# A change to a kernel

A Trainium2 kernel in raw Bass. Each change is traced through the code before it is run; then its result is given, and at the end why.

## The inputs

From the reference program:

~~~python
D_MODEL = 2048
BATCH = 1
SEQ = 512
DEPTH = 1
DEC_BATCH = 8
DEC_SEQ = 8
PAST_LEN = 1024
PAGE_SIZE = 128
HEAD_DIM = 128
POOL_WINDOWS = (2, 4, 8, 16)
POOL_GROUPS = len(POOL_WINDOWS)
POOL_GROUP_WIDTH = D_MODEL // 16
POOL_WIDTH = POOL_GROUPS * POOL_GROUP_WIDTH
POOL_STATE = max(POOL_WINDOWS) - 1
FOX_HEADS = D_MODEL // 256
FOX_WIDTH = FOX_HEADS * HEAD_DIM
MEM_HEADS = 4
MEM_WIDTH = MEM_HEADS * HEAD_DIM
N_MEM = 256
N_BRANCH = 3
IN_COLS = POOL_WIDTH + 3 * FOX_WIDTH + FOX_HEADS + MEM_WIDTH + N_BRANCH * D_MODEL
Q_BLOCK = 128
FORGET_BIAS = 3.0
PEER_HEADS = 8
PEER_N_KEYS = 128
PEER_N_EXPERTS = PEER_N_KEYS * PEER_N_KEYS
PEER_KEY_DIM = 256
PEER_HALF = PEER_KEY_DIM // 2
PEER_TOPK = 16
PEER_BLOCK = 128
RMS_EPS = 1e-6
kernel_name = "pool_fox_mem_peer_hybrid_step"
F32 = jnp.float32
~~~

The reference program's inputs, by name, type and shape:

~~~text
x_prompt: float32 [1, 512, 2048]
x_sample: float32 [8, 8, 2048]
cache_k: float32 [1, 80, 128, 8, 128]
cache_v: float32 [1, 80, 128, 8, 128]
cache_logf: float32 [1, 80, 128, 8]
state_pool: float32 [1, 8, 15, 512]
cache_mem_k: float32 [1, 8, 256, 4, 128]
cache_mem_v: float32 [1, 8, 256, 4, 128]
page_table: int32 [8, 8]
mem_prompt: float32 [1, 256, 2048]
norm_mix_g: float32 [1, 2048]
w_in: float32 [1, 2048, 10248]
b_f: float32 [1, 8]
pool_w: float32 [1, 4, 128, 128]
pool_scale: float32 [1, 512]
mem_norm_g: float32 [1, 2048]
w_mem_k: float32 [1, 2048, 512]
w_mem_v: float32 [1, 2048, 512]
w_up_pool: float32 [1, 512, 2048]
w_up_fox: float32 [1, 1024, 2048]
w_up_mem: float32 [1, 512, 2048]
w_out: float32 [1, 2048, 2048]
norm_ffn_g: float32 [1, 2048]
w_peer_q: float32 [1, 2048, 2048]
peer_subkeys: float32 [1, 8, 2, 128, 128]
peer_u: float32 [1, 16384, 2048]
peer_v: float32 [1, 16384, 2048]
norm_final_g: float32 [2048]
~~~

## The kernel

This version passes the check below. Parts that the changes do not touch are left out, as marked.

~~~python
import numpy as np
from contextlib import ExitStack
import concourse.bass as bass
from concourse import mybir
F32, F32R, I32, U32 = mybir.dt.float32, mybir.dt.float32r, mybir.dt.int32, mybir.dt.uint32
ACT, ALU, AX = mybir.ActivationFunctionType, mybir.AluOpType, mybir.AxisListType
D = 2048
P = 128
KC = D // P
T_P, T_S = 512, 64
T = T_P + T_S
HALF = T // 2
NBLK = 5
ROWS = [128, 128, 128, 128, 64]
DB, DT = 8, 8
FOX, MEM, HD = 8, 4, 128
N_MEM = 256
PAGES, PAGE = 8, 128
N_PHYS = 80
WINDOWS = (2, 4, 8, 16)
STATE = 15
SCALE = float(HD) ** -0.5
# ... lines 23 to 29 left out
GRP = 8
Q0, QM0, K0, V0, U0, F0, NZ = 0, 8, 12, 20, 28, 32, 33
NGATE = 3 * KC
RING = 6
# ... lines 34 to 39 stand in the diff
    def at(name, shape, dtype, offset):
        return nc.alloc_sbuf_tensor_at(name, shape, dtype, offset=BASE + offset)
    live = []
    def sem(name):
        live.append(nc.alloc_semaphore(name=name))
        return live[-1]
# ... lines 46 to 49 left out
    with ctx:
        gates_dram = nc.dram_tensor("gates_scratch", [NGATE, P, T], F32, kind="Internal").ap()
        acts_dram = nc.dram_tensor("activations_scratch", [NTILE, P, ND], F32, kind="Internal").ap()
        x1_dram = nc.dram_tensor("x1_scratch", [3 * P, D], F32, kind="Internal").ap()
        route_dram = nc.dram_tensor("routes_scratch", [N_EXPERTS * ND, 1], F32, kind="Internal").ap()
        ident = at("ident", [P, P], F32, O_IDENT)
        small = at("small", [P, 64], F32, O_SMALL)
# ... lines 57 to 60 left out
        mk_t = at("mk_t", [P, MEM, N_MEM], F32, O_MKT)
        mv_tok = at("mv_tok", [P, 2, MEM * HD], F32, O_MVTOK)
        g_row = at("g_row", [P, D], F32, O_GB)
# ... lines 64 to 80 stand in the diff
                sp.dma_start(raw[:, j, :], w[j * P:(j + 1) * P, :]).then_inc(q["loaded"][j], 16)
            with sp.Fori(1, nj // 4) as i:
                for k in range(4):
                    sp.wait_ge(q["lo"], 4 * i + k - 3)
                    sp.dma_start(raw[:, k, :], w[bass.ds((4 * i + k) * P, P), :]).then_inc(q["loaded"][k], 16)
# ... lines 86 to 88 left out
        def split_hi(act, i, s, q):
            for h in range(2):
                j = 2 * s + h
                act.wait_ge(q["loaded"][j % 4], 16 * (i + j // 4 + 1))
                act.wait_ge(q["mm"], 4 * i + j + 1)
# ... lines 94 to 115 left out
        def multiply_half(pe, par, h, x_hi, x_lo, cols, q, out=None, before=None):
# ... lines 117 to 127 left out
            last.then_inc(q["mm"], 1)
        HALVES = [(0, HALF), (HALF, HALF)]
        def multiply_stripes(pe, n, x_hi, x_lo, cols, q, use=("act", "dve"), between=None):
# ... lines 131 to 139 left out
            pe.sem_inc(q["mm"], q["slots"])
            for u in use:
                pe.sem_inc(q[u], 2)
# ... lines 143 to 151 left out
        def norm_transposed(tag, n_blk, rows, g_in, x_of, load, x_hi, x_lo, stat, xn):
# ... lines 153 to 156 left out
            with nc.Block() as block:
                @block.sync
                def _(sp):
                    sp.dma_start(g_row[:], g_in.rearrange("(o d) -> o d", o=1).to_broadcast([P, D])).then_inc(s_g, 16)
# ... lines 161 to 189 left out
                def _(dve):
                    def norm(b):
                        n = rows[b]
                        dve.wait_ge(s_sq, b + 1)
                        nc.vector.tensor_scalar(ms_[0:n, b:b + 1], ss_[0:n, b:b + 1], 1.0 / D, EPS, ALU.mult,
                                                ALU.add).then_inc(s_ms, 1)
# ... lines 196 to 198 left out
                        nc.vector.scalar_tensor_tensor(out=xn[0:n, b % 2, :], in0=x_of(b), scalar=r_[0:n, b:b + 1],
                                                       in1=g_row[0:n, :], op0=ALU.mult, op1=ALU.mult).then_inc(s_xn, 1)
# ... lines 201 to 233 left out
        q = stream_sems("mem")
        s_vt, s_vo, s_mout = sem("mem_v_transposed"), sem("mem_v_copied"), sem("mem_stored")
        with nc.Block() as block:
# ... lines 237 to 242 left out
            def drain_mem(act, i, s):
                act.wait_ge(q["mm"], 4 * i + 2 * s + 4)
                nc.scalar.activation(mkv_t[:, bass.ds(2 * i + s, 1), :], acc[:, s % 2, 0:1, 0:N_MEM], ACT.Copy).then_inc(q["act"], 1)
# ... lines 246 to 269 left out
        xb = at("xb", [P, 2, D], F32, O_Z)
        xn = at("xn", [P, 2, D], F32, O_Z + 16384)
        norm_transposed("mix", NBLK, ROWS, a["norm_mix_g"], lambda b: xb[0:ROWS[b], b % 2, :],
# ... lines 273 to 282 stand in the diff
        act_z, dve_z = drain_to(z, q1)
        with nc.Block() as block:
# ... lines 285 to 293 left out
            @block.tensor
            def _(pe):
# ... lines 296 to 302 stand in the diff
                load_stripes(sp, a["w_gate"], NGATE, q2)
            @block.gpsimd
# ... lines 305 to 310 stand in the diff
                        pool.dma_start(gates_dram[bass.ds(2 * i + s, 1), :, :].rearrange("o p t -> p (o t)"),
                                       gate_out[:, s, :]).then_inc(s_gst, 16)
# ... lines 313 to 318 stand in the diff
                nc.scalar.activation(gate_out[:, s % 2, :].rearrange("p (b t) -> p b t", b=2), acc[:, s % 2, :, 0:HALF],
                                     ACT.Sigmoid).then_inc(q2["act"], 1)
# ... lines 321 to 327 left out
                    split_lo(dve, i, 1, q2)
            @block.tensor
# ... lines 330 to 343 stand in the diff
        O_K = O_R2 + NBLK * FOX * HD * 4
        PW, SW = 16 + T_P, 24
        ua = at("ua", [P, PW + DB * SW], F32, O_K)
        ub = at("ub", [P, PW + DB * SW], F32, O_K + 2880)
        uc = at("uc", [P, PW + DB * SW], F32, O_K + 5760)
# ... lines 349 to 362 stand in the diff
        s_vtp, s_vtc = sem("v_transposed"), sem("v_copied")
        with nc.Block() as block:
            @block.sync
            def _(sp):
                sp.dma_start(pt[:], a["page_table"]).then_inc(s_pt, 16)
                for dst, name in ((negsel_p[:], "negsel_p"), (negsel_s[:], "negsel_s"), (smask[:], "smask"), (causal[:], "causal"),
                                  (cnt_inv[:], "cnt_inv"), (pool_w[:], "pool_w")):
# ... lines 370 to 380 stand in the diff
                pool.wait_ge(s_st, 16)
                for g in range(4):
                    nc.gpsimd.tensor_copy(st_new[:, g, :, 0:STATE - DT], st_buf[:, g, :, DT:STATE])
                    last = nc.gpsimd.tensor_copy(st_new[:, g, :, STATE - DT:STATE],
                                                 z[:, U0 + g, T_P:T].rearrange("p (b t) -> p b t", b=DB))
                last.then_inc(s_sn, 1)
                pool.wait_ge(s_sn, 1)
                pool.dma_start(a["state_out"], st_new[:]).then_inc(s_lfo, 16)
# ... lines 389 to 395 stand in the diff
            def _(act):
                act.wait_ge(s_fv, 1)
# ... lines 398 to 409 left out
            def _(dve):
# ... lines 411 to 415 left out
                nc.vector.tensor_scalar(lt1[:], z[0:FOX, F0, :], b_f, None, ALU.add).then_inc(s_fv, 1)
# ... lines 417 to 425 left out
                dve.wait_ge(s_pc, 96)
                dve.wait_ge(s_st, 16)
                for g, w in enumerate(WINDOWS):
# ... lines 429 to 435 left out
                    while sh < w:
# ... lines 437 to 439 left out
                        nc.vector.tensor_tensor(dst[:, lo + sh - 1:PW], src[:, lo + sh - 1:PW], src[:, lo - 1:PW - sh], ALU.add)
                        link(nc.vector.tensor_tensor(d3[:, :, lo + sh:SW], s3[:, :, lo + sh:SW], s3[:, :, lo:SW - sh], ALU.add))
# ... lines 442 to 444 left out
                    link(nc.vector.tensor_tensor(t16[:], src[:, 16:32], cnt_inv[:, g, :], ALU.mult))
                    nc.vector.tensor_tensor(pooled[:, 0:16], t16[:], u[:, 0:16], ALU.subtract)
                    nc.vector.scalar_tensor_tensor(out=pooled[:, 16:T_P], in0=src[:, 32:PW], scalar=1.0 / w, in1=u[:, 16:T_P],
                                                   op0=ALU.mult, op1=ALU.subtract)
                    nc.vector.scalar_tensor_tensor(out=pooled[:, T_P:T].rearrange("p (b t) -> p b t", b=DB),
                                                   in0=src[:, PW:].rearrange("p (b c) -> p b c", b=DB)[:, :, 16:SW],
                                                   scalar=1.0 / w, in1=u_s, op0=ALU.mult, op1=ALU.subtract).then_inc(s_pd, 1)
# ... lines 452 to 460 stand in the diff
                    r = ROWS[n // 2]
                    if n >= 2:
# ... lines 463 to 467 left out
                pe.wait_ge(s_pc, 96)
# ... lines 469 to 477 left out
        k_ring = at("k_ring", [P, RING, 1024], F32, O_K)
        v_ring = at("v_ring", [P, RING, 1024], F32, O_Z + V0 * T * 4)
        place = [O_K + RING * 4096]
        def then(name, shape, dtype):
            size = int(np.prod(shape[1:])) * 4
            t_ = at(name, shape, dtype, place[0])
# ... lines 484 to 535 left out
        S = {c: {x: sem(f"att_{w}_{x}") for x in ("logits", "max", "negmax", "exps", "recips", "probs", "weighted", "drained")}
             for c, w in (("p", "prompt"), ("s", "sample"))}
# ... lines 538 to 547 left out
        def source(item, which, eng):
            u, b, k = item
            if u < PAIRS:
                row = (2 * u + b) * PAGES + k
                page = eng.value_load(pt[0:1, row:row + 1], min_val=0, max_val=N_PHYS - 1)
# ... lines 553 to 555 left out
        with nc.Block() as block:
# ... lines 557 to 591 left out
            def _(dve):
                def negmax(c, n):
# ... lines 594 to 605 left out
                    else:
                        dve.sem_inc(q["max"], 1)
                    m = 3 if len(parts) > 1 else 0
                    nc.vector.tensor_scalar(nmax[c][:, n % 2:n % 2 + 1], stat[c][:, n % 2, m:m + 1], -SCALE, None, ALU.mult).then_inc(q["negmax"], 1)
                def normalise(c, n):
# ... lines 611 to 617 left out
                    else:
                        dve.sem_inc(q["recips"], 1)
# ... lines 620 to 622 left out
                    nc.vector.tensor_scalar(w, w, rinv[c][:, n % 2:n % 2 + 1], None, ALU.mult).then_inc(q["probs"], 1)
# ... lines 624 to 700 left out
            def _(pe):
# ... lines 702 to 714 left out
                def keys_item(item):
# ... lines 716 to 724 left out
                    if u >= PAIRS:
# ... lines 726 to 730 left out
                        if done:
                            pe.wait_ge(s_ku, j + 1)
                            pe.sem_inc(S["s"]["logits"], 1)
# ... lines 734 to 772 left out
                def values_item(item):
# ... lines 774 to 783 left out
                    if u >= PAIRS:
# ... lines 785 to 789 left out
                        if done:
                            pe.wait_ge(s_vu, j + 1)
                            pe.sem_inc(S["s"]["weighted"], 1)
# ... lines 793 to 832 left out
        g_in = at("g_in", [P, 2, 3, T], F32, O_GB)
        tmp = at("merge_tmp", [P, T], F32, O_GB + 13824)
        merged = at("merged", [P, T], F32, O_Z + 2 * KC * T * 4)
        s_bh = sem("branches_split")
        with nc.Block() as block:
# ... lines 838 to 841 left out
            @block.vector
            def _(dve):
                for g in range(4):
# ... lines 845 to 851 stand in the diff
        with nc.Block() as block:
            @block.sync
            def _(sp):
                load_stripes(sp, a["w_up"], KC, q3)
# ... lines 856 to 862 left out
            def _(act):
                def drain(i, s):
                    act.wait_ge(s_mrd, 2 * i + s + 1)
                    nc.scalar.activation(m_hi[:, bass.ds(2 * i + s, 1), :], merged[:].rearrange("p (o t) -> p o t", o=1), ACT.Copy).then_inc(s_mh, 1)
                lagged(act, KC, lambda i, s: split_hi(act, i, s, q3), drain)
            @block.vector
            def _(dve):
                def two(t_):
                    return t_.rearrange("p (b t) -> p b t", b=2)
# ... lines 872 to 878 stand in the diff
                    nc.vector.tensor_tensor(two(tmp[:]), tps[:, 0:2, 0:HALF], two(g_in[:, par, 1, :]), ALU.mult).then_inc(s_m1, 1)
                    dve.wait_ge(s_m1, n + 2)
                    nc.vector.tensor_tensor(merged[:], merged[:], tmp[:], ALU.add).then_inc(s_mch, 1)
                    dve.wait_ge(s_mch, n + 1)
                    nc.vector.tensor_tensor(two(tmp[:]), tps[:, 2:4, 0:HALF], two(g_in[:, par, 2, :]), ALU.mult).then_inc(s_m2, 1)
                    dve.wait_ge(s_m2, n + 2)
                    nc.vector.tensor_tensor(merged[:], merged[:], tmp[:], ALU.add).then_inc(s_mrd, 1)
                    dve.wait_ge(s_mh, n + 1)
                    nc.vector.tensor_tensor(m_lo[:, bass.ds(n, 1), :], merged[:].rearrange("p (o t) -> p o t", o=1),
                                            m_hi[:, bass.ds(n, 1), :].bitcast(F32), ALU.subtract).then_inc(s_ml, 1)
# ... lines 889 to 895 stand in the diff
                pe.sem_inc(s_ml, 1)
                def one(i, s):
# ... lines 898 to 907 left out
                    for h in range(2):
                        pe.wait_ge(q3["lo"], 4 * i + 2 * s + h + 1)
                        multiply_half(pe, par, h, bt_hi, bt_lo, HALVES, q3, out=out, before=before)
                with pe.Fori(0, KC // 2) as i:
                    one(i, 0)
                    one(i, 1)
        recycle()
# ... lines 915 to 921 stand in the diff
            def _(sp):
                load_stripes(sp, a["w_out"], KC, q4)
            @block.gpsimd
            def _(pool):
                pool.dma_start(x1[:, 0:4, :], a["x"][0:T_P, :].rearrange("(b p) d -> p b d", p=P)).then_inc(s_xl, 16)
                pool.dma_start(x1[0:T_S, 4, :], a["x"][T_P:T, :]).then_inc(s_xl, 16)
# ... lines 928 to 934 stand in the diff
            @block.vector
            def _(dve):
                def drain(i, s):
                    n, par = 2 * i + s, s % 2
                    dve.wait_ge(s_ot, n + 3)
                    dst = x1[:, 0:4, bass.ds(n * P, P)]
                    nc.vector.tensor_tensor(dst, tps[:, 2 * par, :].rearrange("p (b t) -> p b t", b=4), dst, ALU.add)
                    dst = x1[0:T_S, 4, bass.ds(n * P, P)]
                    nc.vector.tensor_tensor(dst, tps[0:T_S, 2 * par + 1, 0:P], dst, ALU.add).then_inc(s_oa, 1)
                dve.wait_ge(s_xl, 32)
                lagged(dve, KC, lambda i, s: split_lo(dve, i, s, q4), drain)
            @block.tensor
            def _(pe):
                def between(i, s):
                    n, par = 2 * i + s, s % 2
                    pe.wait_ge(q4["act"], n + 3)
# ... lines 951 to 955 left out
                pe.sem_inc(s_ot, 2)
                pe.sem_inc(s_oa, 2)
                multiply_stripes(pe, KC, m_hi, m_lo, HALVES, q4, use=("act",), between=between)
        recycle()
        h_hi = at("h_hi", [P, KC, T], F32R, O_R1)
        h_lo = at("h_lo", [P, KC, T], F32R, O_R2)
# ... lines 962 to 968 stand in the diff
            def _(sp):
                load_stripes(sp, a["w_pq"], 2 * PH, q5)
            @block.scalar
            def _(act):
                lagged(act, 2 * PH, lambda i, s: split_hi(act, i, s, q5), lambda i, s: act_q(act, i, s))
            @block.vector
            def _(dve):
                lagged(dve, 2 * PH, lambda i, s: split_lo(dve, i, s, q5), lambda i, s: dve_q(dve, i, s))
            @block.tensor
            def _(pe):
                multiply_stripes(pe, 2 * PH, h_hi, h_lo, HALVES, q5)
        recycle()
        place = [O_T + 2 * PH * T * 4]
        def then(name, shape, dtype):
            size = int(np.prod(shape[1:])) * 4
            t_ = at(name, shape, dtype, place[0])
            place[0] += (size + 31) // 32 * 32
            return t_
# ... lines 987 to 1013 left out
        with nc.Block() as block:
# ... lines 1015 to 1020 left out
            def _(pool):
# ... lines 1022 to 1027 left out
                for k in range(8):
                    pool.dma_start(cells[k], zero[:].unsqueeze(1).to_broadcast([P, N_EXPERTS * ND // (8 * P * 512), 512])).then_inc(s_z1, 16)
# ... lines 1030 to 1061 left out
            def _(dve):
                def topk(b, par, r):
                    count = [0]
                    def link(ins):
# ... lines 1066 to 1068 left out
                        dve.sem_inc(s_tick, 1)
                    dve.wait_ge(s_qkc, 4 * b + 4)
                    dve.sem_inc(s_tick, 1)
# ... lines 1072 to 1115 left out
                    dve.sem_inc(s_dd, 1)
# ... lines 1117 to 1124 left out
        ring = at("ring", [P, 3, D], F32, O_T)
        hrow = at("h_row", [P, D], F32, O_T + 24576)
# ... lines 1127 to 1132 left out
        eidx_s = at("expert_sample", [P, HC], I32, O_WTS + 768)
        gate_s = at("gate_sample", [P, HC], F32, O_WTS + 1024)
        stage_e = at("expert_stage", [P, 3, 8], I32, O_WTS + 1280)
        stage_r = at("route_stage", [P, 2, 8], I32, O_WTS + 1376)
# ... lines 1137 to 1143 stand in the diff
        s_prep, s_moved, s_hrs, s_hmv, s_used_s = (sem(x) for x in (
            "sample_tables_copied", "sample_tables_moved", "sample_rows_ready", "sample_rows_moved", "u_sample_row_used"))
        s_used, s_stg, s_sct, s_ptick = sem("u_row_used"), sem("indices_staged"), sem("gates_scattered"), sem("route_tick")
        s_dots, s_gel = sem("dots_done"), sem("gelu_done")
        with nc.Block() as block:
            @block.sync
            def _(sp):
                sp.dma_start(g_row[:], a["norm_ffn_g"].rearrange("(o d) -> o d", o=1).to_broadcast([P, D])).then_inc(s_gl2, 16)
                load_stripes(sp, a["w_peer_u"], NTILE, q6)
            @block.gpsimd
            def _(pool):
                pool.sem_inc(s_used, 2)
                pool.sem_inc(s_used_s, 1)
# ... lines 1157 to 1167 left out
                with pool.Fori(0, NEXP // 2) as i:
                    for s in range(2):
# ... lines 1170 to 1172 left out
                        nc.gpsimd.tensor_copy(stage_e[:, s, 0:1], eidx[:, bass.ds(n, 1), 0]).then_inc(s_stg, 1)
                        nc.gpsimd.tensor_copy(stage_r[:, s, 0:NBLK], route[:, bass.ds(n, 1), :].rearrange("p o b -> p (o b)")).then_inc(s_stg, 1)
                        nc.gpsimd.tensor_copy(stage_g[:, s, 0:NBLK], gate[:, bass.ds(n, 1), :].rearrange("p o b -> p (o b)")).then_inc(s_stg, 1)
                        pool.wait_ge(s_stg, 7 * i + 3 * s + 3)
                        pool.sem_inc(s_ptick, 1)
                        for b in range(1, 4):
                            r = ROWS[b]
                            pool.indirect_dma_start(route_dram, bass.IndirectOffsetOnAxis(ap=stage_r[0:r, s, b:b + 1], axis=0),
                                                    stage_g[0:r, s, b:b + 1], None, compute_op=ALU.add).then_inc(s_sct, 16)
                        pool.indirect_dma_start(ring[:, s, :], None, a["peer_u"],
                                                bass.IndirectOffsetOnAxis(ap=stage_e[:, s, 0:1], axis=0)).then_inc(s_gat[s], 16)
                    pool.wait_ge(s_used_s, i + 1)
                    nc.gpsimd.tensor_copy(stage_e[:, 2, 0:1], eidx_s[:, bass.ds(i, 1)]).then_inc(s_stg, 1)
                    pool.wait_ge(s_stg, 7 * i + 7)
                    pool.sem_inc(s_ptick, 1)
                    pool.indirect_dma_start(ring[:, 2, :], None, a["peer_u"],
                                            bass.IndirectOffsetOnAxis(ap=stage_e[:, 2, 0:1], axis=0)).then_inc(s_gat[2], 16)
                pool.wait_ge(s_sct, 48 * NEXP)
            def drain_u(act, i, s):
                act.wait_ge(q6["mm"], 4 * i + 2 * s + 6)
                act.wait_ge(s_st[s], 16 * i)
                nc.scalar.activation(a_out[:, s, :], acc[:, s, 0, 0:ND], ACT.Gelu).then_inc(q6["act"], 1)
                act.wait_ge(q6["act"], 2 * i + s + 3)
                act.dma_start(acts_dram[bass.ds(2 * i + s, 1), :, :].rearrange("o p t -> p (o t)"), a_out[:, s, :]).then_inc(s_st[s], 16)
            @block.scalar
            def _(act):
                lagged(act, NTILE, lambda i, s: split_hi(act, i, s, q6), lambda i, s: drain_u(act, i, s))
# ... lines 1200 to 1204 left out
            def _(dve):
                def dot(i, s):
                    dve.wait_ge(s_gat[s], 16 * i + 16)
                    nc.vector.scalar_tensor_tensor(out=ring[:, s, :], in0=ring[:, s, :], scalar=1.0, in1=hrow[:], op0=ALU.mult,
                                                   op1=ALU.mult, accum_out=dots[:, bass.ds(2 * i + s, 1)]).then_inc(s_used, 1)
                    if s == 1:
                        dve.wait_ge(s_gat[2], 16 * i + 16)
                        nc.vector.scalar_tensor_tensor(out=ring[:, 2, :], in0=ring[:, 2, :], scalar=1.0, in1=hrow_s[:], op0=ALU.mult,
                                                       op1=ALU.mult, accum_out=dots[:, bass.ds(i + NEXP, 1)]).then_inc(s_used_s, 1)
                dve.wait_ge(s_gl2, 16)
                nc.vector.scalar_tensor_tensor(out=hrow[:], in0=x1[:, 0, :], scalar=rstd2[:, 0:1], in1=g_row[:],
                                               op0=ALU.mult, op1=ALU.mult).then_inc(s_hr, 1)
                dve.wait_ge(s_hr, 1)
                nc.vector.scalar_tensor_tensor(out=hrow_s[0:T_S], in0=x1[0:T_S, 4, :], scalar=rstd2[0:T_S, 4:5], in1=g_row[0:T_S],
                                               op0=ALU.mult, op1=ALU.mult).then_inc(s_hrs, 1)
                dve.wait_ge(s_hmv, 16)
                lagged(dve, NTILE, lambda i, s: split_lo(dve, i, s, q6), dot)
                dve.wait_ge(s_used, 2 + NEXP)
                dve.wait_ge(s_used_s, 1 + HC)
                dve.sem_inc(s_dots, NEXP)
                dve.wait_ge(s_gel, 1)
                nc.vector.tensor_tensor(wts[:, 0:NEXP], dots[:, 0:NEXP], gate[:, :, 0], ALU.mult)
                nc.vector.tensor_tensor(wts[:, NEXP:], dots[:, NEXP:], gate_s[:], ALU.mult)
            @block.tensor
            def _(pe):
                multiply_stripes(pe, NTILE, h_hi, h_lo, [(P, ND)], q6, use=("act",))
# ... lines 1231 to 1234 left out
        ring_v = at("ring_v", [P, 3, D], F32, O_R1 + 4 * GRP * ND * 4)
        out_t = at("out_t", [P, KC, ND], F32, O_T)
        O_AG = O_T + KC * ND * 4
# ... lines 1238 to 1244 stand in the diff
        s_gat = [sem(f"v_row_gathered{k}") for k in range(3)]
        s_used_s = sem("v_sample_row_used")
        s_used, s_stg, s_ptick, s_vt2 = sem("v_row_used"), sem("v_index_staged"), sem("v_tick"), sem("v_add_tick")
        with nc.Block() as block:
            @block.sync
            def _(sp):
                w = a["w_peer_v"]
                def load_tile(tile, par):
                    sp.dma_start(ag[:, par, 0, :], acts_dram[bass.ds(tile, 1), :, :].rearrange("o p t -> p (o t)")).then_inc(s_ag[par], 16)
                    sp.dma_start(ag[:, par, 1, :], route_dram.rearrange("(n t) o -> n (t o)", t=ND)[bass.ds(tile * P, P), :]).then_inc(s_ag[par], 16)
                for t_ in range(GRP):
                    if t_ >= 2:
                        sp.wait_ge(s_hm, t_ - 1)
                    load_tile(t_, t_ % 2)
                    if t_ < 4:
                        sp.dma_start(raw[:, t_, :], w[t_ * P:(t_ + 1) * P, :]).then_inc(q7["loaded"][t_], 16)
# ... lines 1261 to 1263 left out
                def halves(i, k):
                    sp.wait_ge(q7["lo"], 4 * i + k - 3)
                    sp.dma_start(raw[:, k, :], w[bass.ds((4 * i + k) * P, P), :]).then_inc(q7["loaded"][k], 16)
# ... lines 1267 to 1277 left out
            def _(pool):
                for k in range(4):
                    nc.gpsimd.memset(out_t[:, 4 * k:4 * k + 4, :], 0.0).then_inc(s_clr, 1)
                pool.sem_inc(s_used, 2)
                pool.sem_inc(s_used_s, 1)
                pool.sem_inc(s_hl, 2)
                def product(tile, par, loads):
                    pool.wait_ge(s_ag[par], 32 * loads)
                    pool.wait_ge(s_hl, tile + 1)
                    nc.gpsimd.tensor_tensor(hf[:, par, :], ag[:, par, 0, :], ag[:, par, 1, :], ALU.mult).then_inc(s_hm, 1)
                for t_ in range(GRP):
                    product(t_, t_ % 2, t_ // 2 + 1)
                def rows(i, build):
                    for s in range(2):
# ... lines 1292 to 1295 left out
                        nc.gpsimd.tensor_copy(stage_e[:, s, 0:1], eidx[:, bass.ds(n, 1), 0]).then_inc(s_stg, 1)
                        pool.wait_ge(s_stg, 3 * i + s + 1)
                        pool.sem_inc(s_ptick, 1)
                        pool.indirect_dma_start(ring_v[:, s, :], None, a["peer_v"],
                                                bass.IndirectOffsetOnAxis(ap=stage_e[:, s, 0:1], axis=0)).then_inc(s_gat[s], 16)
                    pool.wait_ge(s_used_s, i + 1)
                    nc.gpsimd.tensor_copy(stage_e[:, 2, 0:1], eidx_s[:, bass.ds(i, 1)]).then_inc(s_stg, 1)
                    pool.wait_ge(s_stg, 3 * i + 3)
                    pool.sem_inc(s_ptick, 1)
                    pool.indirect_dma_start(ring_v[:, 2, :], None, a["peer_v"],
                                            bass.IndirectOffsetOnAxis(ap=stage_e[:, 2, 0:1], axis=0)).then_inc(s_gat[2], 16)
# ... lines 1307 to 1335 left out
            def _(act):
                for t_ in range(GRP):
                    round_tile(act, t_, t_ % 2, t_hi[:, t_:t_ + 1, :])
                def before(i, s, par, j, build, first):
                    if build:
                        act.wait_ge(q7["mm"], 4 * first + 4)
# ... lines 1342 to 1344 left out
            def _(dve):
# ... lines 1346 to 1351 left out
                def after(i, s, par, j, build):
# ... lines 1353 to 1358 left out
                    nc.vector.scalar_tensor_tensor(out=x1[:, 0, :], in0=ring_v[:, s, :], scalar=w, in1=x1[:, 0, :],
                                                   op0=ALU.mult, op1=ALU.add).then_inc(s_used, 1)
                    if s == 1:
# ... lines 1362 to 1364 left out
                        nc.vector.scalar_tensor_tensor(out=x1[:, 4, :], in0=ring_v[:, 2, :], scalar=w, in1=x1[:, 4, :],
                                                       op0=ALU.mult, op1=ALU.add).then_inc(s_used_s, 1)
                    for h in range(2):
                        dve.wait_ge(q7["mm"], 4 * i + 2 * s + h + 5)
                        dst = out_t[:, bass.ds(4 * j + 2 * s + h, 1), :] if not isinstance(j, int) else out_t[:, 4 * j + 2 * s + h:4 * j + 2 * s + h + 1, :]
                        nc.vector.tensor_tensor(dst, acc[:, s, h:h + 1, 0:ND], dst, ALU.add).then_inc(q7["dve"], 1)
                sweep(dve, lambda *_: None, lambda i, s: split_lo(dve, i, s, q7), after)
            @block.tensor
            def _(pe):
                pe.sem_inc(q7["mm"], 4)
                pe.sem_inc(q7["dve"], 4)
                with pe.Fori(0, NG // 2) as gg:
                    for par in range(2):
                        with pe.Fori(0, GRP // 2) as j:
                            for s, h in ((0, 0), (0, 1), (1, 0), (1, 1)):
                                n = 2 * KC * gg + KC * par + 4 * j + 2 * s + h
                                pe.wait_ge(q7["lo"], n + 1)
                                pe.wait_ge(q7["dve"], n + 1)
                                pe.wait_ge(s_hl, 2 * GRP * gg + GRP * par + GRP + 1)
                                for c in range(GRP):
# ... lines 1385 to 1387 left out
                                    t_ = GRP * par + c
# ... lines 1389 to 1391 left out
                                last.then_inc(q7["mm"], 1)
# ... lines 1393 to 1403 left out
        with nc.Block() as block:
            @block.sync
            def _(sp):
                sp.dma_start(g_fin[:], a["norm_final_g"].rearrange("(o d) -> o d", o=1).to_broadcast([P, D])).then_inc(s_gf, 16)
# ... lines 1408 to 1437 left out
            def _(dve):
                def add(n):
# ... lines 1440 to 1442 left out
                    for g in range(4):
# ... lines 1444 to 1449 left out
                        nc.vector.tensor_tensor(dst, src, dst, ALU.add).then_inc(s_fadd, 1)
                def mean(n):
# ... lines 1452 to 1454 left out
                    nc.vector.tensor_scalar(fin[0:r, 1, b:b + 1], fin[0:r, 0, b:b + 1], 1.0 / D, EPS, ALU.mult, ALU.add).then_inc(s_fms, 1)
                def norm(n):
# ... lines 1457 to 1463 left out
                    nc.vector.scalar_tensor_tensor(out=y[0:r, n % 2, :], in0=x1[0:r, b, :], scalar=fin[0:r, 2, b:b + 1], in1=g_fin[0:r],
                                                   op0=ALU.mult, op1=ALU.mult).then_inc(s_fy, 1)
# ... lines 1466 to 1479 left out
def _expert_stripes(v):
    return np.ascontiguousarray(v.reshape(NTILE // GRP, GRP, P, KC, P).transpose(0, 3, 2, 1, 4)).reshape(NTILE // GRP * KC * P, GRP * P)
def _constants():
    ident = np.eye(P, dtype=np.float32)
    negsel_p = np.zeros((FOX, FOX, P), np.float32)
    negsel_s = np.zeros((DB, FOX, DB, FOX, DT), np.float32)
# ... lines 1486 to 1489 left out
    smask = np.full((FOX, DT, DB, DB, DT), NEG, np.float32)
    for b in range(DB):
        for t in range(DT):
            smask[:, t, b, b, 0:t + 1] = 0.0
    causal = np.where(np.arange(P)[None, :] <= np.arange(P)[:, None], 0.0, NEG).astype(np.float32)
    cnt = np.array([[1.0 / min(t + 1, w) for t in range(16)] for w in WINDOWS], np.float32)
    return {
        "ident": ident, "negsel_p": negsel_p, "negsel_s": negsel_s.reshape(DB * FOX, DB, FOX * DT),
# ... lines 1498 to 1503 stand in the diff
    import concourse.bacc as bacc
    from concourse.bass_utils import run_bass_kernel_spmd
    g = {k: np.asarray(v) for k, v in inputs.items()}
# ... lines 1507 to 1510 left out
    for name, n in (("u", pw), ("q", fw), ("k", fw), ("v", fw), ("f", FOX), ("qm", mw), ("g", 3 * D)):
        cols[name] = w_in[:, o:o + n]
        o += n
    w_z = np.concatenate([cols["q"], cols["qm"], cols["k"], cols["v"], cols["u"], cols["f"], np.zeros((D, P - FOX), np.float32)], axis=1)
    w_gate = cols["g"].reshape(D, 3, KC, P).transpose(0, 2, 1, 3).reshape(D, 3 * D)
    arrays = {
        "x": np.concatenate([g["x_prompt"].reshape(T_P, D), g["x_sample"].reshape(T_S, D)]),
        "mem_prompt": g["mem_prompt"].reshape(N_MEM, D),
        "w_z": _half_stripes(w_z), "w_gate": _half_stripes(w_gate),
        "w_mem": _half_stripes(np.concatenate([g["w_mem_k"][0], g["w_mem_v"][0]], axis=1)),
        "w_up": _half_stripes(np.concatenate([g["w_up_pool"][0], g["w_up_fox"][0], g["w_up_mem"][0]], axis=0)),
# ... lines 1522 to 1563 left out
~~~

## The check

Each version is built for the chip and then run in the instruction-level simulator with its race detector on. The run must end, and the outputs must be finite and agree with the reference within bounds. A version can fail by a data race, a semaphore race, a deadlock, NaN or inf, wrong values, a read of memory that it has not written, or a refusal by the build. The simulator fills memory that was never written with NaN and refuses most reads of bytes that still belong to an earlier tile.

## Change 1, to the kernel above

~~~diff
--- before.py
+++ after.py
@@ -34,6 +34,7 @@
 BASE = 16512
 O_IDENT, O_SMALL, O_MKT, O_MVTOK, O_GB, O_ATT, O_Z, O_R1 = 0, 512, 1536, 5632, 9728, 17920, 27168, 103200
 O_X1 = O_ATT
+O_CAUS, O_LF, O_CP, O_CS, O_CNT = O_ATT, O_ATT + 512, O_ATT + 2816, O_ATT + 4864, O_ATT + 8992
 O_R2, O_W = O_R1 + KC * T * 4, O_R1 + 2 * KC * T * 4
 def build(nc, a):
     ctx = ExitStack()
@@ -64,17 +65,17 @@
         raw = at("w_raw", [P, 4, 1024], F32, O_W)
         w_hi = at("w_hi", [P, 2, 1024], F32R, O_W + 16384)
         w_lo = at("w_lo", [P, 2, 1024], F32R, O_W + 24576)
-        x_hi_slots = at("w_hi_more", [P, 2, 1024], F32R, O_X1 + D * 4)
-        x_lo_slots = at("w_lo_more", [P, 2, 1024], F32R, O_X1 + 2 * D * 4)
+        def more_slots(tag, hi_at, lo_at):
+            return at(f"w_hi_{tag}", [P, 2, 1024], F32R, hi_at), at(f"w_lo_{tag}", [P, 2, 1024], F32R, lo_at)
         acc = ctx.enter_context(nc.psum_tensor("acc", [P, 2, 2, 512], F32))
         tps = ctx.enter_context(nc.psum_tensor("tps", [P, 4, 512], F32))
-        def stream_sems(tag, slots=2):
+        def stream_sems(tag, more=None):
             return dict(loaded=[sem(f"{tag}_w_loaded{k}") for k in range(4)], hi=sem(f"{tag}_hi_ready"),
                         lo=sem(f"{tag}_lo_ready"), mm=sem(f"{tag}_half_done"),
-                        act=sem(f"{tag}_act_drained"), dve=sem(f"{tag}_dve_drained"), slots=slots)
+                        act=sem(f"{tag}_act_drained"), dve=sem(f"{tag}_dve_drained"), more=more, slots=4 if more else 2)
         def slot(q, j):
             k = j % q["slots"]
-            return (w_hi[:, k, :], w_lo[:, k, :]) if k < 2 else (x_hi_slots[:, k - 2, :], x_lo_slots[:, k - 2, :])
+            return (w_hi[:, k, :], w_lo[:, k, :]) if k < 2 else tuple(t_[:, k - 2, :] for t_ in q["more"])
         def load_stripes(sp, w, n, q):
             nj = 2 * n
             for j in range(4):
@@ -273,10 +274,10 @@
                         lambda b: a["x"][b * P:b * P + ROWS[b], :], x_hi, x_lo, (ss, ms, rstd), xn)
         def drain_to(dst_t, q):
             def by_act(act, i, s):
-                act.wait_ge(q["mm"], 4 * i + 2 * s + 4)
+                act.wait_ge(q["mm"], 4 * i + 2 * s + 2 + q["slots"])
                 nc.scalar.activation(dst_t[:, bass.ds(2 * i + s, 1), 0:HALF], acc[:, s % 2, 0, 0:HALF], ACT.Copy).then_inc(q["act"], 1)
             def by_dve(dve, i, s):
-                dve.wait_ge(q["mm"], 4 * i + 2 * s + 4)
+                dve.wait_ge(q["mm"], 4 * i + 2 * s + 2 + q["slots"])
                 nc.vector.tensor_copy(dst_t[:, bass.ds(2 * i + s, 1), HALF:T], acc[:, s % 2, 1, 0:HALF]).then_inc(q["dve"], 1)
             return by_act, by_dve
         q1 = stream_sems("proj")
@@ -296,7 +297,11 @@
                 multiply_stripes(pe, NZ, x_hi, x_lo, HALVES, q1)
         gate_out = at("gate_out", [P, 2, T], F32, O_GB)
         q2 = stream_sems("gate")
+        c_s = at("c_s", [DB * FOX, PAGES * PAGE + DT], F32, O_CS)
+        pages = at("pages", [DB * FOX, PAGES], I32, O_SMALL + 768)
+        head_row = at("head_of_row", [DB * FOX, 8], F32, O_SMALL + 800)
         s_gfree, s_gst, s_zst = sem("gate_buffer_free"), sem("gate_stored"), sem("z_stored")
+        s_pgl, s_pgi, s_lfg = sem("pages_loaded"), sem("page_rows"), sem("past_logf_gathered")
         with nc.Block() as block:
             @block.sync
             def _(sp):
@@ -305,6 +310,16 @@
             def _(pool):
                 pool.sem_inc(s_gfree, 2)
                 pool.dma_start(a["z_out"], z[:, K0:F0, :]).then_inc(s_zst, 16)
+                by_sample = a["page_table"].rearrange("o (b j) -> b (o j)", b=DB)
+                for b in range(DB):
+                    pool.dma_start(pages[b * FOX:(b + 1) * FOX, :], by_sample[b:b + 1, :].to_broadcast([FOX, PAGES])).then_inc(s_pgl, 16)
+                pool.dma_start(head_row[:], a["head_row"]).then_inc(s_pgl, 16)
+                pool.wait_ge(s_pgl, 16 * (DB + 1))
+                nc.gpsimd.tensor_scalar(pages[:], pages[:], float(FOX), head_row[:, 0:1], ALU.mult, ALU.add).then_inc(s_pgi, 1)
+                pool.wait_ge(s_pgi, 1)
+                for j in range(PAGES):
+                    pool.indirect_dma_start(c_s[:, j * PAGE:(j + 1) * PAGE], None, a["cache_logf"],
+                                            bass.IndirectOffsetOnAxis(ap=pages[:, j:j + 1], axis=0)).then_inc(s_lfg, 16)
                 with pool.Fori(0, NGATE // 2) as i:
                     for s in range(2):
                         pool.wait_ge(q2["act"], 2 * i + s + 3)
@@ -313,6 +328,7 @@
                         pool.wait_ge(s_gst, 32 * i + 16 * s + 16)
                         pool.sem_inc(s_gfree, 1)
                 pool.wait_ge(s_zst, 16)
+                pool.wait_ge(s_lfg, 16 * PAGES)
             def drain_gate(act, i, s):
                 act.wait_ge(q2["mm"], 4 * i + 2 * s + 4)
                 act.wait_ge(s_gfree, 2 * i + s + 1)
@@ -330,14 +346,12 @@
             def _(pe):
                 multiply_stripes(pe, NGATE, x_hi, x_lo, HALVES, q2, use=("act",))
         recycle()
-        O_CAUS, O_LF, O_CP, O_CS, O_CNT = O_ATT, O_ATT + 512, O_ATT + 2816, O_ATT + 4864, O_ATT + 8992
         negsel_p = at("negsel_p", [FOX, FOX, P], F32, O_GB)
         negsel_s = at("negsel_s", [DB * FOX, DB, FOX * DT], F32, O_GB + 4096)
         smask = at("smask", [FOX * DT, DB, T_S], F32, O_GB + 6144)
         causal = at("causal", [P, P], F32, O_CAUS)
         logf = at("logf", [FOX, T], F32, O_LF)
         c_p = at("c_p", [FOX, T_P], F32, O_CP)
-        c_s = at("c_s", [DB * FOX, PAGES * PAGE + DT], F32, O_CS)
         cnt_inv = at("cnt_inv", [P, 4, 16], F32, O_CNT)
         b_t = at("b_t", [P, KC, T], F32, O_R1)
         v_tok = at("v_tok", [P, NBLK, FOX * HD], F32, O_R2)
@@ -349,14 +363,13 @@
         pooled = at("pooled", [P, T], F32, O_K + 8640)
         pool_w = at("pool_w", [P, 4, P], F32, O_K + 11008)
         ones = at("ones", [DB * FOX, PAGES * PAGE + DT], F32, O_K + 13120)
-        lf_raw = at("lf_raw", [DB * FOX, PAGES * PAGE + DT], F32, O_K + 17280)
         lt1 = at("lt1", [FOX, T], F32, O_K + 21440)
         lt2 = at("lt2", [FOX, T], F32, O_K + 23808)
         pt = at("pt", [1, DB * PAGES], I32, O_SMALL + 512)
         st_buf = at("state_buf", [P, 4, DB, STATE], F32, O_W + 20000)
         st_new = at("state_new", [P, 4, DB, STATE], F32, O_W + 22016)
         t16 = at("pool_head", [P, 16], F32, O_W + 24000)
-        s_pc, s_pt, s_plf, s_pln, s_lfo = (sem(f"prep_{x}") for x in ("consts", "page_table", "past_logf", "new_logf", "logf_stored"))
+        s_pc, s_pt, s_pln, s_lfo = (sem(f"prep_{x}") for x in ("consts", "page_table", "new_logf", "logf_stored"))
         s_fa, s_fv, s_init = sem("prep_logf_act"), sem("prep_logf_dve"), sem("prep_cleared")
         s_un, s_st, s_pd, s_ym, s_yo = (sem(f"pool_{x}") for x in ("chain", "state_loaded", "pooled", "mixed", "drained"))
         s_sn = sem("state_assembled")
@@ -370,11 +383,6 @@
                     sp.dma_start(dst, a[name]).then_inc(s_pc, 16)
                 sp.dma_start(st_buf[:], a["state_pool"]).then_inc(s_st, 16)
                 sp.wait_ge(s_pt, 16)
-                for b in range(DB):
-                    for j in range(PAGES):
-                        page = sp.value_load(pt[0:1, b * PAGES + j:b * PAGES + j + 1], min_val=0, max_val=N_PHYS - 1)
-                        sp.dma_start(lf_raw[b * FOX:(b + 1) * FOX, j * PAGE:(j + 1) * PAGE],
-                                     a["cache_logf"][bass.ds(page * FOX, FOX), :]).then_inc(s_plf, 16)
             @block.gpsimd
             def _(pool):
                 nc.gpsimd.memset(ones[:], 1.0).then_inc(s_init, 1)
@@ -389,7 +397,7 @@
                 pool.wait_ge(s_fv, 3)
                 pool.dma_start(a["logf_out"], logf[:]).then_inc(s_lfo, 16)
                 for b in range(DB):
-                    pool.dma_start(lf_raw[b * FOX:(b + 1) * FOX, PAGES * PAGE:],
+                    pool.dma_start(c_s[b * FOX:(b + 1) * FOX, PAGES * PAGE:],
                                    logf[:, T_P + b * DT:T_P + (b + 1) * DT]).then_inc(s_pln, 16)
                 pool.wait_ge(s_lfo, 32)
             @block.scalar
@@ -452,9 +460,8 @@
                     dve.wait_ge(s_ym, g + 1)
                     nc.vector.tensor_scalar(b_t[:, g, :].rearrange("p (b t) -> p b t", b=2), acc[:, 0, :, 0:HALF],
                                             pool_scale[:, g:g + 1], None, ALU.mult).then_inc(s_yo, 1)
-                dve.wait_ge(s_plf, 16 * DB * PAGES)
                 dve.wait_ge(s_pln, 16 * DB)
-                nc.vector.tensor_tensor_scan(c_s[:], ones[:], lf_raw[:], 0.0, ALU.mult, ALU.add)
+                nc.vector.tensor_tensor_scan(c_s[:], ones[:], c_s[:], 0.0, ALU.mult, ALU.add)
             @block.tensor
             def _(pe):
                 for n in range(2 * NBLK):
@@ -845,7 +852,7 @@
                     dve.wait_ge(s_bh, g + 1)
                     nc.vector.tensor_tensor(bt_lo[:, 4 * g:4 * g + 4, :], b_t[:, 4 * g:4 * g + 4, :],
                                             bt_hi[:, 4 * g:4 * g + 4, :].bitcast(F32), ALU.subtract)
-        q3 = stream_sems("merge")
+        q3 = stream_sems("merge", more_slots("merge", O_MKT, O_ATT))
         s_gl = [sem(f"gates_loaded{k}") for k in range(2)]
         s_m0, s_m1, s_m2 = sem("pool_branch_taken"), sem("fox_branch_taken"), sem("mem_branch_taken")
         s_mch, s_mrd, s_mh, s_ml = sem("merge_chain"), sem("merged_ready"), sem("merged_hi"), sem("merged_lo")
@@ -872,7 +879,7 @@
                 def drain(i, s):
                     n = 2 * i + s
                     par = s % 2
-                    dve.wait_ge(q3["mm"], 4 * i + 2 * s + 4)
+                    dve.wait_ge(q3["mm"], 4 * i + 2 * s + 6)
                     dve.wait_ge(s_gl[par], 16 * (i + s // 2 + 1))
                     dve.wait_ge(s_ml, n + 1)
                     nc.vector.tensor_tensor(two(merged[:]), acc[:, par, :, 0:HALF], two(g_in[:, par, 0, :]), ALU.mult).then_inc(s_m0, 1)
@@ -889,7 +896,7 @@
                 lagged(dve, KC, lambda i, s: split_lo(dve, i, s, q3), drain)
             @block.tensor
             def _(pe):
-                pe.sem_inc(q3["mm"], 2)
+                pe.sem_inc(q3["mm"], 4)
                 pe.sem_inc(s_m0, 2)
                 pe.sem_inc(s_m1, 1)
                 pe.sem_inc(s_m2, 1)
@@ -915,7 +922,7 @@
         O_T = O_X1 + NBLK * D * 4
         x1 = at("x1", [P, NBLK, D], F32, O_X1)
         mo = at("mo", [P, 2, T], F32, O_T)
-        q4 = stream_sems("out")
+        q4 = stream_sems("out", more_slots("out", O_MKT, O_GB))
         s_xl, s_ot, s_oa = sem("x_reloaded"), sem("out_transposed"), sem("out_added")
         with nc.Block() as block:
             @block.sync
@@ -928,7 +935,7 @@
             @block.scalar
             def _(act):
                 def drain(i, s):
-                    act.wait_ge(q4["mm"], 4 * i + 2 * s + 4)
+                    act.wait_ge(q4["mm"], 4 * i + 2 * s + 6)
                     act.wait_ge(s_ot, 2 * i + s + 1)
                     nc.scalar.activation(mo[:, s % 2, :].rearrange("p (b t) -> p b t", b=2), acc[:, s % 2, :, 0:HALF], ACT.Copy).then_inc(q4["act"], 1)
                 lagged(act, KC, lambda i, s: split_hi(act, i, s, q4), drain)
@@ -962,7 +969,7 @@
         hn = at("hn", [P, 2, D], F32, O_T)
         norm_transposed("ffn", NBLK, ROWS, a["norm_ffn_g"], lambda b: x1[0:ROWS[b], b, :], None, h_hi, h_lo, (ss2, ms2, rstd2), hn)
         qp = at("qp", [P, 2 * PH, T], F32, O_T)
-        q5 = stream_sems("peerq")
+        q5 = stream_sems("peerq", q4["more"])
         act_q, dve_q = drain_to(qp, q5)
         with nc.Block() as block:
             @block.sync
@@ -1137,7 +1144,7 @@
         stage_g = at("gate_stage", [P, 2, 8], F32, O_WTS + 1440)
         tail_i = at("sample_second_experts", [T_S, HC], I32, O_T + 34048 + 8 * ND + 512)
         assert O_T + 34048 + 8 * ND + 768 <= O_WTS
-        q6 = stream_sems("peeru", slots=4)
+        q6 = stream_sems("peeru", more_slots("peeru", O_X1 + D * 4, O_X1 + 2 * D * 4))
         s_gl2, s_hr = sem("ffn_g_reloaded"), sem("h_row_ready")
         s_st = [sem(f"activations_stored{k}") for k in range(2)]
         s_gat = [sem(f"u_row_gathered{k}") for k in range(3)]
@@ -1238,7 +1245,7 @@
         ag = at("act_and_gate", [P, 2, 2, ND], F32, O_AG)
         hf = at("tile_full", [P, 2, ND], F32, O_AG + 4 * ND * 4)
         assert O_AG + 6 * ND * 4 <= O_WTS
-        q7 = stream_sems("peerv", slots=4)
+        q7 = stream_sems("peerv", q6["more"])
         s_ag = [sem(f"act_and_gate_loaded{k}") for k in range(2)]
         s_hm, s_hh, s_hl = sem("tile_product"), sem("tile_hi_ready"), sem("tile_lo_ready")
         s_clr = sem("out_cleared")
@@ -1498,6 +1505,7 @@
         "smask": smask.reshape(FOX * DT, DB, T_S), "causal": causal,
         "cnt_inv": np.ascontiguousarray(np.broadcast_to(cnt, (P, 4, 16))),
         "token": np.ascontiguousarray((np.arange(P)[:, None] + (np.arange(8)[None, :] - 1) * P).astype(np.float32)),
+        "head_row": np.ascontiguousarray(np.broadcast_to((np.arange(DB * FOX) % FOX).astype(np.float32)[:, None], (DB * FOX, 8))),
         "iota16": np.ascontiguousarray(np.broadcast_to(np.arange(PTOP, dtype=np.float32), (P, PTOP))),
     }
 def kernel(**inputs):
~~~

### Trace

1. The hunks, in order.
   - Hunk 1: `O_CAUS … O_CNT` move to the top of the file, with the same values.
   - Hunk 2: `x_hi_slots`/`x_lo_slots` become `more_slots(tag, hi_at, lo_at)`. `stream_sems` takes `more`, and slots are 4 if it is given, else 2.
   - Hunk 3: the `drain_to` waits become `4*i + 2*s + 2 + q["slots"]`.
   - Hunks 4 to 6 (gate block): `c_s`, `pages`, `head_row`, semaphores `s_pgl`, `s_pgi`, `s_lfg`, and page-table and gather DMAs on gpsimd.
   - Hunks 7 to 11 (prep): `lf_raw`, `s_plf` and the sync engine's 64 page loads go; the tail of `c_s` is stored directly, and the scan runs in place.
   - Hunks 12 to 14 (merge): four slots at `O_MKT` and `O_ATT`, drain constant 6, PE start count 4.
   - Hunks 15 to 17: q4 slots at `O_MKT`/`O_GB`, drain constant 6, and q5 reuses them.
   - Hunks 18 and 19: q6 and q7 with their former addresses. Hunk 20: the constant `head_row`.

2. Slot counting. `split_hi` waits `q["mm"] >= 4*i + j + 1`, with `mm` started at the slot count. With four slots, halves 0 to 3 pass on the starting 4, and half 4 (i=1, j=0) needs 5, which is half 0 finished. That is the half that used slot 0. Stripe n is finished at 4 + 2n + 2 = 2n + 6. For i=0, s=0 that is 6; for i=7, s=1 it is 28+2+6 = 36 = 4 + 32, the last count of 16 stripes. The constants of q3, q4 and q5 (2+4) match, and q1 keeps 2+2 = 4. The raw-buffer wait on `q["lo"]` is untouched. The body of `multiply_half` is left out; q6 already ran with four slots through the same helper.

3. Small addresses of hunk 4. `small` is 512 to 768, and `pt` is 1024 to 1280 (64 words). `pages` at 1280 takes 32 bytes, and `head_row` at 1312 takes 32 more, ending at 1344, below `O_MKT` = 1536. `c_s` lies at 17920+4864 = 22784 and takes 1032*4 = 4128 bytes, ending at 26912, which is exactly `O_CNT`. In the gate block `gate_out` covers 9728 to 14336, so the gather meets no printed neighbour.

4. Are the gather's indices ready? Eight page-table DMAs and one `head_row` DMA add 16 each, 144 in all, and `pool.wait_ge(s_pgl, 16 * (DB + 1))` asks 144. The full multiple is needed, since the Trainium skill states that only the full count of 16 per DMA means the data landed. The integer `tensor_scalar` computes page*8 + head, at most 79*8+7 = 639, exact in fp32. `pool.wait_ge(s_pgi, 1)` precedes the indirect DMAs. Row page*8+head matches the removed `bass.ds(page * FOX, FOX)`. Eight gathers give 128, and the end waits `16 * PAGES` = 128. All operands are SBUF or DRAM, legal for gpsimd.

5. The removed wait in prep. `s_plf` guarded the past columns; these now land in the gate block, closed by `pool.wait_ge(s_lfg, 16 * PAGES)` before that block ends. The new columns are 1024 to 1031 of `c_s`, guarded by `s_pln >= 128`. Nothing else in prep covers 22784 to 26912: `c_p` ends at 17920+4864 = 22784, and `cnt_inv` starts at 26912. The scan reads each `c_s` element where it writes it, with equal patterns, so there is no shifted overlap.

6. Slots of q4 and q5. hi covers 1536 to 9728 (8192 bytes) and lo covers 9728 to 17920; `x1` starts at 17920. `mk_t` and `mv_tok` belong to attention, which is over. `g_row` sits in the lo region. It is loaded inside `norm_transposed("ffn")`, which lies between the two streams, and loaded again in the q6 block under `s_gl2`. No live overlap appears here.

7. Slots of q3, hi part: 1536 to 9728, over `mk_t` and `mv_tok`, with attention finished. Nothing printed in the merge reads either.

8. Slots of q3, lo part: `more_slots("merge", O_MKT, O_ATT)` puts `w_lo_merge` at 17920 with 2*1024*4 = 8192 bytes, so 17920 to 26112. Does anything in the merge live there? `g_in = at("g_in", [P, 2, 3, T], F32, O_GB)` takes 2*3*576*4 = 13824 bytes from 9728, ending at 23552. `tmp` at `O_GB + 13824` takes 2304 bytes, 23552 to 25856. Neither line is in the diff. So both extend past `O_GB`'s 8192 bytes into `O_ATT`.

9. The overlap in detail. `g_in[:, 1]` starts at 9728+6912 = 16640: gate 0 is 16640 to 18944, gate 1 is 18944 to 21248, gate 2 is 21248 to 23552. Lo slot 2 is 17920 to 22016 and lo slot 3 is 22016 to 26112. Slot 2 thus covers part of gate 0, all of gate 1 and part of gate 2; slot 3 covers the rest of gate 2 and all of `tmp`.

10. Does a wait separate them? Trip i=0: halves j=2 and 3 (stripe 1) use lo slots 2 and 3. The VectorE drain of stripe 0 waits `q3["mm"] >= 6`, which is stripe 0 finished only, then `s_gl[0]` and `s_ml`, and writes `tmp`. PE reads slot 3 for stripe 1, half 1, after `q3["lo"] >= 4`. Nothing printed makes the `tmp` writes of drain 0 wait for that read. If `split_lo` for stripe 1 is queued before drain 0, as the name `lagged` suggests, PE's read and the `tmp` write run unordered.

11. The loads of `g_in[:, 1]` come from a queue in left-out lines. Their natural guard is that the earlier drain consumed the buffer; the first load for stripe 1 has no earlier consumer. `split_lo` of half 2 waits on its raw load and hi split, with no wait on `s_gl[1]` in what is printed. A DMA write and a VectorE write over 17920 to 22016 then stand unordered. Even if ordered, drain of stripe 1 (`g_in[:, 1, 0]`) needs PE finished with stripe 1, whose lo slots hold the same bytes: both cannot be live together, so either gates or low parts are lost.

12. Weighing. The prep and gather rewrite closes, led by the 144-count wait. The fault that stands is the merge's lo slots over `g_in[:, 1]` and `tmp`. It corrupts values on any order, but the race detector should meet the unordered accesses first, so a data race is forecast ahead of wrong values.

Verdict before the run: it fails with a data race (chance of passing: 4 in 100).

### Result

The version failed with a data race.

~~~text
RaceCondition: Single-core race (core 0)
WRITE(w_lo_merge_8046) without proper synchronization with prior op WRITE(g_in_8012) that updates gates_loaded1 to 16, but this WRITE only waited on gates_loaded1 >= 0 since its last clear or decrement (532 increments before that are not counted). The prior op is SDMA packets on SWDGE queue 0 (qPoolDynamic) engines 0,1,2,3,4,5,6,7,8,9,10,11,12,13,14,15 (#149 on engine 0).
Prior Instruction I-8110 :  PL DMACopy out=[dt.float32@g_in_8012_set+1728:[[3456, 128], [576, 3], [1, 576]]] in=[dt.float32@gates_scratch_set+221184:[[576, 128], [73728, 3], [1, 576]]] queue=qPoolDynamic mode=Copy oob_is_err=True cce_op=AluOpType.bypass single_packet=False ant_dge_precooked=False  update:S[gates_loaded1]+=16
Current Instruction I-8239 : DVE TensorTensor wait:S[merge_hi_ready]>=R[DVE_tmp_8236] out=[dt.float32r@w_lo_merge_8046_set:[[2048, 128], [1, 1024]]] in=[dt.float32@w_raw_54_set+2048:[[4096, 128], [1, 1024]], dt.float32@w_hi_merge_8045_set:[[2048, 128], [1, 1024]]] op=AluOpType.subtract  update:S[merge_lo_ready]++1
~~~

## Trying a fix

Step 11 found this fault: the gate DMA into `g_in` at element 1728, which is `g_in[:, 1]`, raises `gates_loaded1`, and VectorE's write of `w_lo_merge` from `w_raw` element 2048 (half 2) waits on `merge_hi_ready`, not on `gates_loaded1`. By step 9 the bytes are shared, so the merge needs storage apart.

~~~diff
--- before.py
+++ after.py
@@ -853,5 +853,5 @@
                     nc.vector.tensor_tensor(bt_lo[:, 4 * g:4 * g + 4, :], b_t[:, 4 * g:4 * g + 4, :],
                                             bt_hi[:, 4 * g:4 * g + 4, :].bitcast(F32), ALU.subtract)
-        q3 = stream_sems("merge", more_slots("merge", O_MKT, O_ATT))
+        q3 = stream_sems("merge")
         s_gl = [sem(f"gates_loaded{k}") for k in range(2)]
         s_m0, s_m1, s_m2 = sem("pool_branch_taken"), sem("fox_branch_taken"), sem("mem_branch_taken")
@@ -880,5 +880,5 @@
                     n = 2 * i + s
                     par = s % 2
-                    dve.wait_ge(q3["mm"], 4 * i + 2 * s + 6)
+                    dve.wait_ge(q3["mm"], 4 * i + 2 * s + 4)
                     dve.wait_ge(s_gl[par], 16 * (i + s // 2 + 1))
                     dve.wait_ge(s_ml, n + 1)
@@ -897,5 +897,5 @@
             @block.tensor
             def _(pe):
-                pe.sem_inc(q3["mm"], 4)
+                pe.sem_inc(q3["mm"], 2)
                 pe.sem_inc(s_m0, 2)
                 pe.sem_inc(s_m1, 1)
~~~

The merge returns to its two slots at `O_W`, with start count 2 and drain constant 4, so nothing it writes for weights meets `g_in` or `tmp`. The 8192 bytes at `O_MKT` cannot hold both extra pairs, which need 16384. The gather and the four slots of q4 and q5 stay. The remaining risks are wrong gathered values, and a race in the out or peer-query stream that the first one hid; their counts and addresses agree. Chance of passing: 88 in 100.

The patched version passed the check.

The run confirms that the merge is free of the race and that the change's other parts pass together; it was not run on a chip, and no hunk was tested alone. The patch cures the fault, since no weight slot of the merge now overlaps `g_in` or `tmp`. It gives up the merge's four slots, and with them the PE's chance to lag four halves behind the splits.

## Why change 1 failed

The rule comes from the message: when a DMA and an engine write the same bytes, the later write must be ordered after the earlier one's completion. Before the change q3 had two slots, inside `w_hi` and `w_lo` from `O_W` on, so `g_in` and `tmp` could outgrow the 8192 bytes at `O_GB` without meeting a stream slot.

A chip would be harmed too: the Trainium skill calls unsynchronised concurrent access to one memory a real hazard, and gates or low parts could be overwritten.

The trace in hindsight. The forecast of a data race was right. Step 9's byte ranges and step 11's pair decided it, and both hold. The result settles step 11's doubt about the left-out load lines: no wait there orders the load before the split.

Step 12, "corrupts values on any order", is not shown. If the load lands after `mm` reaches 8, when PE has read slots 2 and 3, the load spares stripe 1's low parts, and the split of stripe 1, which came earlier, spares the gates. Step 11, "either gates or low parts are lost", fails by the same order. That order concerns only the load of `g_in[:, 1]`; whether the `tmp` writes spoil slot 3 rests on left-out lines.

Step 10 rests on `lagged`, which is left out. Its pair, the `tmp` writes against PE's read of slot 3 (23552 to 25856), was reported by no run and stays unsettled. The patched version does not have it.

To carry over. When a change places new buffers at fixed offsets, add up the full byte span of every tile allocated there in the same phase, including tiles the diff does not touch that outgrow the region whose name they start at.
